# A change to a kernel

A Trainium2 kernel in raw Bass. Each change is traced through the code before it is run; then its result is given, and at the end why.

## The inputs

From the reference program:

~~~python
D_MODEL = 1024
BATCH = 1
SEQ = 1024
DEPTH = 1
GRID_W = 64
CTX_LEN = 256
HEAD_DIM = 64
N_HEADS_A = 8
N_KV_A = 2
GQA_GROUP = N_HEADS_A // N_KV_A
N_HEADS_B = 8
WIDTH_A = N_HEADS_A * HEAD_DIM
WIDTH_KV_A = N_KV_A * HEAD_DIM
WIDTH_B = N_HEADS_B * HEAD_DIM
MIX_WIDTH = WIDTH_A + WIDTH_B
IN_WIDTH = WIDTH_A + 2 * WIDTH_KV_A + 3 * WIDTH_B
WINDOW = 128
BLOCK_A = 128
NA_ROWS = 8
NA_COLS = 16
NA_Q_COLS = 16
NA_K_COLS = 32
N_EXPERTS = 32
TOP_K = 4
D_FF_EXPERT = D_MODEL
SWIGLU_LIMIT = 7.0
SWIGLU_ALPHA = 1.702
MOE_BLOCK = 128
ROPE_BASE = 10000.0
EPS = 1e-6
NEG_INF = -1e30
kernel_name = 'hybrid_window_natten_moe_dit_block'
_drawn_inputs = setup_inputs
def setup_inputs(seed: int = 0) -> dict:
    key = jax.random.key(seed)
    ks = jax.random.split(key, 22)
    f32 = jnp.float32
    def nrm(k, shape, s):
        return jax.random.normal(k, shape, f32) * s
    def gain(k, shape):
        return 1.0 + 0.05 * jax.random.normal(k, shape, f32)
    return {
        'x': nrm(ks[0], (BATCH, SEQ, D_MODEL), 1.0),
        'c': nrm(ks[1], (BATCH, D_MODEL), 1.0),
        'ctx': nrm(ks[2], (BATCH, CTX_LEN, D_MODEL), 1.0),
        'c_ctx': nrm(ks[3], (D_MODEL,), 1.0),
        'w_ada': nrm(ks[4], (DEPTH, D_MODEL, 6 * D_MODEL), 0.5 * D_MODEL ** -0.5),
        'b_ada': nrm(ks[5], (DEPTH, 6 * D_MODEL), 0.01),
        'g_pre_mix': gain(ks[6], (DEPTH, D_MODEL)),
        'g_post_mix': gain(ks[7], (DEPTH, D_MODEL)),
        'g_pre_ffn': gain(ks[8], (DEPTH, D_MODEL)),
        'g_post_ffn': gain(ks[9], (DEPTH, D_MODEL)),
        'w_in': nrm(ks[10], (DEPTH, D_MODEL, IN_WIDTH), D_MODEL ** -0.5),
        'g_grp_a': gain(ks[11], (DEPTH, WIDTH_A)),
        'g_grp_b': gain(ks[12], (DEPTH, WIDTH_B)),
        'sink_a': nrm(ks[13], (DEPTH, N_HEADS_A), 0.5),
        'rpb_b': nrm(ks[14], (DEPTH, N_HEADS_B, 2 * NA_ROWS - 1, 2 * NA_COLS - 1), 0.2),
        'w_out': nrm(ks[15], (DEPTH, MIX_WIDTH, D_MODEL), MIX_WIDTH ** -0.5),
        'w_router': nrm(ks[16], (DEPTH, D_MODEL, N_EXPERTS), D_MODEL ** -0.5),
        'b_router': nrm(ks[17], (DEPTH, N_EXPERTS), 0.01),
        'w_mlp1': nrm(ks[18], (DEPTH, N_EXPERTS, D_MODEL, 2 * D_FF_EXPERT), D_MODEL ** -0.5),
        'b_mlp1': nrm(ks[19], (DEPTH, N_EXPERTS, 2 * D_FF_EXPERT), 0.01),
        'w_mlp2': nrm(ks[20], (DEPTH, N_EXPERTS, D_FF_EXPERT, D_MODEL), D_FF_EXPERT ** -0.5),
        'b_mlp2': nrm(ks[21], (DEPTH, N_EXPERTS, D_MODEL), 0.01),
    }
def setup_inputs(seed=0):
    import zlib
    import numpy as np
    out = dict(_drawn_inputs(seed))
    spreads = {}
    factors = {'g_post_ffn': 3.78,
     'sink_a': 8.0,
     'rpb_b': 2.883,
     'b_router': 3.642,
     'b_mlp1': 8.0,
     'b_mlp2': 8.0}
    for name, (base, spread) in spreads.items():
        noise = np.random.default_rng([zlib.crc32(name.encode()), seed]).standard_normal(out[name].shape)
        drawn = base * np.exp(spread * noise) if base else spread * noise
        out[name] = __import__('jax').numpy.asarray(drawn.astype(out[name].dtype))
    for name, factor in factors.items():
        out[name] = (out[name] * factor).astype(out[name].dtype)
    return out
~~~

## The kernel

This version passes the check below. Parts that the changes do not touch are left out, as marked.

~~~python
import concourse.bass as bass
from concourse import mybir
from contextlib import ExitStack
import numpy as np
F32 = mybir.dt.float32
F32R = mybir.dt.float32r
BF16 = mybir.dt.bfloat16
I32 = mybir.dt.int32
U32 = mybir.dt.uint32
ALU = mybir.AluOpType
ACT = mybir.ActivationFunctionType
AX = mybir.AxisListType
P = 128
D = 1024
KD = D // P
SEQ, CTX = 1024, 256
T = SEQ // P
TC = CTX // P
HD = 64
# ... lines 20 to 25 left out
E, TOPK, FF = 32, 4, 1024
# ... lines 27 to 30 left out
UNIT = 512
# ... lines 32 to 38 left out
HALF = P // 2
PAIR_ROWS = P + HALF
PAIR_STEPS, SINGLE_STEPS = E + 1, 56
PAIR_SLOTS, SINGLE_SLOTS = PAIR_ROWS * PAIR_STEPS, P * SINGLE_STEPS
SLOTS = PAIR_SLOTS + SINGLE_SLOTS
PAIR_AT, SINGLE_AT, PAIR_COUNT, SINGLE_COUNT, TRIPLE_COUNT = 0, P, 2 * P, 2 * P + 1, 2 * P + 2
MIN_PAIRS = 2
CHUNKS = SLOTS // HALF
PAIR_CHUNKS = PAIR_SLOTS // HALF
GROUPS = TOPK * T
# ... lines 49 to 54 left out
THIRDS = ROW_HIGH + GROUPS
IOTA = THIRDS + E
# ... lines 57 to 60 left out
ROUTE_COLS = TRI + 2 * P
# ... lines 62 to 66 left out
def constants():
# ... lines 68 to 108 left out
    table = np.zeros((P, ROUTE_COLS), f)
# ... lines 110 to 128 left out
class Kernel:
    def __init__(self, nc, io):
        self.nc, self.io = nc, io
    def build(self):
        nc, io = self.nc, self.io
        with ExitStack() as ctx:
            self.semaphores = ctx.enter_context(ExitStack())
            self.psum = ctx.enter_context(nc.psum_tensor("psum", [P, 8, 512], F32))
            self.ident = ctx.enter_context(nc.sbuf_tensor("ident", [P, P], F32))
# ... lines 138 to 140 left out
            words = TOPK * T * E // 2
# ... lines 142 to 144 left out
            self.table = ctx.enter_context(nc.sbuf_tensor("step_table", [1, 2 * P + 3], I32))
# ... lines 146 to 153 left out
            self.y_d = dram("y_d", (TOPK * SEQ + P, D))
            with ExitStack() as until_middle:
                self.ring = until_middle.enter_context(nc.sbuf_tensor("ring", [P, 2, KD, UNIT], F32))
                with ExitStack() as until_attention:
                    qkv = lambda name, shape, dt=F32: until_attention.enter_context(nc.sbuf_tensor(name, shape, dt))
# ... lines 159 to 166 left out
            self.bias2 = ctx.enter_context(nc.sbuf_tensor("bias2", [E, D], F32))
            self.weights = ctx.enter_context(nc.sbuf_tensor("weights", [P, T, TOPK], F32))
            self.by_expert = ctx.enter_context(nc.sbuf_tensor("by_expert", [P, T, E], F32))
            self.dve_own = self.semaphores.enter_context(nc.semaphore("dve_own_late"))
            self.wring = ctx.enter_context(nc.sbuf_tensor("wring", [P, RING, KD, UNIT], F32))
# ... lines 172 to 177 stand in the diff
def scope(K, ctx):
    nc = K.nc
    sb = lambda name, shape, dt=F32: ctx.enter_context(nc.sbuf_tensor(name, shape, dt))
    sem = lambda name: K.semaphores.enter_context(nc.semaphore(name))
    return sb, sem
def linker(engine, sem, base=0):
    n = [0]
    def link(ins):
        n[0] += 1
        ins.then_inc(sem, 1)
        engine.wait_ge(sem, base + n[0])
    link.count = n
    return link
def front(K):
    nc, io, ps, ring = K.nc, K.io, K.psum, K.ring
# ... lines 193 to 195 left out
    with ctx:
# ... lines 197 to 257 left out
        LOW, HIGH = slice(HD, P), slice(0, HD)
# ... lines 259 to 267 left out
        def _(sp):
            sp.dma_start(crow[0:8, :], io["c"][0].rearrange("(k p) -> k p", p=P)).then_inc(c_loaded, 16)
            sp.dma_start(crow[8:16, :], io["c_ctx"].rearrange("(k p) -> k p", p=P)).then_inc(c_loaded, 16)
            sp.dma_start(K.ident[:, :], io["k_ident"]).then_inc(c_loaded, 16)
# ... lines 272 to 311 left out
        def _(pool):
# ... lines 313 to 324 left out
            pool.dma_start(K.skew_d.rearrange("q n k -> q (n k)"), io["k_zeros"].to_broadcast([GRID_W, BROWS * BW])).then_inc(skew_zeroed, 16)
# ... lines 326 to 331 left out
        def _(act):
# ... lines 333 to 335 left out
            def mean(t):
# ... lines 337 to 341 left out
                act.activation(stat[:, t, 1:2], stat[:, t, 0:1], ACT.Sqrt, bias=K.eps[:, :], scale=1.0 / D).then_inc(rms_done, 1)
# ... lines 343 to 355 left out
            for g, (u, kind, j, col, part, width) in enumerate(groups):
# ... lines 357 to 361 left out
                if kind in ("qa", "ka") and part < 2:
                    if rope >= 2:
                        act.wait_ge(rope_done, rope - 1)
                    act.activation(raw[:, rope % 2, :], ps[:, bank, :], ACT.Copy, scale=HD ** -0.5 if kind == "qa" else 1.0).then_inc(group_copied, 1)
# ... lines 366 to 378 left out
                act.activation(dst, ps[:, bank, 0:width], ACT.Copy, scale=HD ** -0.5 if kind == "qb" else 1.0).then_inc(group_copied, 1)
        @block.vector
        def _(dve):
            link = linker(dve, dve_own)
            dve.wait_ge(sig_done, 1)
            dve.tensor_tensor(csilu, crow, csig, ALU.mult).then_inc(silu_done, 1)
# ... lines 385 to 387 left out
            def ada(u):
                dve.wait_ge(ada_done, u + 1)
                row = modrow[0:2, u * UNIT:(u + 1) * UNIT]
                dve.tensor_tensor(row, ps[0:2, u % 2, :], row, ALU.add).then_inc(mod_done, 1)
            def scale(t):
                dve.wait_ge(rms_done, t + 1)
                link(dve.reciprocal(stat[:, t, 2:3], stat[:, t, 1:2]))
                dve.tensor_scalar(xin(t), xin(t), stat[:, t, 2:3], None, ALU.mult).then_inc(x_scaled, 1)
# ... lines 396 to 414 left out
            for r in range(2):
                modc = ps[:, 2, 0:32].rearrange("p (n r) -> p r n", r=2)[:, r, :]
                dve.scalar_tensor_tensor(aff[:, r, 0, :], modc[:, 8:16], 1.0, K.colv[:, 32:40], ALU.add, ALU.mult).then_inc(aff_done, 1)
# ... lines 418 to 484 left out
        def _(pe):
            pe.wait_ge(silu_done, 1)
            pe.wait_ge(c_loaded, 48)
            pe.transpose(ps[:, 2, 0:16], csilu, K.ident[0:16, 0:16]).then_inc(ct_done, 1)
# ... lines 489 to 563 left out
def attention(K):
    nc, io, ps, ring = K.nc, K.io, K.psum, K.ring
    w_out = io["w_out"][0].rearrange("(k p) n -> p k n", p=P)
    ctx = ExitStack()
    with ctx:
# ... lines 569 to 573 left out
        S = sb("S", [P, 2, LB + CTX])
# ... lines 575 to 583 left out
        bias_loaded = [sem("bias_loaded0"), sem("bias_loaded1")]
# ... lines 585 to 601 left out
        def _(sp):
# ... lines 603 to 609 left out
            def load_bias(i, part, first):
                sp.wait_ge(bias_free, 2 * i + part + 1)
                for half in range(2):
                    src = K.bias_d.rearrange("q n k -> q (n k)")
                    src = bass.AP(tensor=src.tensor, offset=(first[half] + RPB_R * HEADS * part) * GRID_W, ap=[[BROWS * GRID_W, GRID_W], [RPB_R * GRID_W, HEADS], [1, LB]])
                    sp.dma_start(bias[GRID_W * half:GRID_W * (half + 1), HEADS * part:HEADS * part + HEADS, :], src).then_inc(bias_loaded[part], 16)
# ... lines 616 to 624 left out
            first = first_rows(0)
# ... lines 626 to 628 left out
            with sp.Fori(0, T - 1) as i:
                first = first_rows(i + 1)
# ... lines 631 to 644 left out
        def _(pool):
            pool.memset(zeros[:, :], 0.0).then_inc(zeros_set, 1)
            pool.dma_start(sink[:, :], io["sink_a"].to_broadcast([P, NHA])).then_inc(sink_loaded, 16)
            pool.sem_inc(bias_ready, 2)
            with pool.Fori(0, T) as i:
                pool.wait_ge(mask_b_loaded, 16 * i + 16)
                for part in range(2):
                    pool.wait_ge(bias_loaded[part], 32 * i + 32)
                    rows = bias[:, HEADS * part:HEADS * part + HEADS, :]
                    pool.tensor_tensor(rows, rows, mask_b[:, :].rearrange("p (a n) -> p a n", a=1).to_broadcast([P, HEADS, LB]), ALU.add).then_inc(bias_ready, 1)
# ... lines 655 to 657 left out
        def _(pe):
# ... lines 659 to 679 left out
            with pe.Fori(0, T) as i:
# ... lines 681 to 690 left out
                def values(s):
# ... lines 692 to 700 left out
                    for c in range(chunks):
                        row = (start >> 7) + c if c < local else None
# ... lines 703 to 719 left out
        def _(act):
# ... lines 721 to 723 left out
            def query(first, n, start):
                part, to, heads, source = q_piece(first, n)
                act.activation(qh[to, heads, :], source[part, :, bass.ds(start, P)], ACT.Copy).then_inc(q_high, 1)
# ... lines 727 to 733 left out
            with act.Fori(0, T) as i:
                next_start = act.value_load(tiles[0:1, bass.ds(i * TCOLS + (2 * TCOLS - 1), 1)], min_val=0, max_val=SEQ - P)
                def evacuate(s):
                    act.wait_ge(pt_done, i * NH + s + 1)
                    act.wait_ge(pv_done, i * NH + s + 1)
                    act.activation(PT[:, s % 2, 0:512], ps[:, 4, :], ACT.Copy).then_inc(pt_low, 1)
# ... lines 740 to 756 left out
        def _(dve):
# ... lines 758 to 768 left out
            def mask(s, at, link):
# ... lines 770 to 772 left out
                if s < NHA:
                    link(dve.tensor_tensor_reduce(S[:, s % 2, 0:keys(s)], flat[:, 128:768], mask_a[:, :], 1.0, sink[:, s:s + 1], ALU.add, ALU.max, mx[:, s, 0:1]))
                    dve.tensor_scalar(negm[:, s:s + 1], mx[:, s, 0:1], -1.0, None, ALU.mult).then_inc(s_masked, 1)
                else:
                    dve.tensor_tensor_reduce(S[:, s % 2, 0:LB], flat[:, 0:LB], bias[:, s - NHA, :], 1.0, NEG, ALU.add, ALU.max, mx[:, s, 0:1])
                    link(dve.tensor_tensor_reduce(S[:, s % 2, LB:LB + CTX], flat[:, LB:LB + CTX], zeros[:, :], 1.0, NEG, ALU.add, ALU.max, mx[:, s, 1:2]))
                    dve.tensor_scalar(negm[:, s:s + 1], mx[:, s, 0:1], mx[:, s, 1:2], -1.0, ALU.max, ALU.mult).then_inc(s_masked, 1)
# ... lines 780 to 788 left out
            with dve.Fori(0, T) as i:
# ... lines 790 to 795 left out
                def output(g):
# ... lines 797 to 806 left out
                    dve.tensor_tensor(o[:, g, :].rearrange("p (h d) -> p h d", h=NHA), ps[:, 6 + g, :].rearrange("p (h d) -> p h d", h=NHA), r, ALU.mult).then_inc(o_scaled, 1)
# ... lines 808 to 833 left out
def middle(K):
    nc, io, ps, ring = K.nc, K.io, K.psum, K.ring
    ctx = ExitStack()
    with ctx:
        sb, sem = scope(K, ctx)
        mix, xin = sb("mix", [P, 2, D]), sb("xres", [P, 2, D])
        mix_hi, mix_lo = sb("mix_hi", [P, 2, KD, P], F32R), sb("mix_lo", [P, 2, KD, P], F32R)
        out_hi, out_lo = sb("out_hi", [P, 2, KD, UNIT], F32R), sb("out_lo", [P, 2, KD, UNIT], F32R)
        h2T, h2T2 = sb("h2T", [P, KD, P]), sb("h2T2", [P, KD, P])
# ... lines 843 to 854 stand in the diff
        gate1, scale2, shift2, gain = sb("gate1", [P, D]), sb("scale2", [P, D]), sb("shift2", [P, D]), sb("gain", [P, 2, D])
        w_router, b_router = sb("w_router", [P, KD, E]), sb("b_router", [P, E])
        stat = sb("stat3", [P, T, 6])
        grp = sb("group_stat", [P, T, 3, 2])
        route = sb("route", [P, ROUTE_COLS])
# ... lines 860 to 862 left out
        chosen, before = sb("chosen", [P, T, E], BF16), sb("before", [P, T + 1, E], BF16)
# ... lines 864 to 871 left out
        slotf, sloti, split_i, split_f = sb("slotf", [P, GROUPS]), sb("sloti", [P, GROUPS], I32), sb("split_i", [P, 2, GROUPS], I32), sb("split_f", [P, 2, GROUPS])
        same = sb("same", [P, GROUPS, HALF], BF16)
        passed, ended = sb("passed", [P, 3, E]), sb("ended", [P, 3])
        pairs, triples, rest = sb("pairs", [1, 2]), sb("triples", [1, 2]), sb("rest", [1, 2])
        column = sb("column", [P, 2])
        rowf, spare = sb("rowf", [P, CHUNKS]), sb("spare", [P, CHUNKS])
        high = sb("high", [P, CHUNKS])
# ... lines 879 to 882 left out
        xr_loaded = [sem("xr_loaded0"), sem("xr_loaded1")]
        stored = [sem("stored0"), sem("stored1")]
        mt_done, mt_copied, proj_done, x1_done, h2_done, h2_shifted = (sem(n) for n in ("mt_done", "mt_copied", "proj_done", "x1_done", "h2_done", "h2_shifted"))
# ... lines 886 to 896 stand in the diff
        TABS = 3
        h2ts = [h2T, h2T2]
        w_high, w_low, mt_high, braw_loaded = sem("w_high"), sem("w_low"), sem("mt_high"), sem("braw_loaded")
        block = ctx.enter_context(nc.Block())
# ... lines 901 to 915 left out
        def _(pool):
            for dst, src in ((gate1, K.mod_d[0:1, 2 * D:3 * D]), (shift2, K.mod_d[0:1, 3 * D:4 * D]), (scale2, K.mod_d[0:1, 4 * D:5 * D])):
                pool.dma_start(dst[:, :], src.to_broadcast([P, D])).then_inc(rows_loaded, 16)
            pool.dma_start(gain[:, 0, :], io["g_post_mix"].to_broadcast([P, D])).then_inc(rows_loaded, 16)
            pool.dma_start(gain[:, 1, :], io["g_pre_ffn"].to_broadcast([P, D])).then_inc(rows_loaded, 16)
            pool.dma_start(w_router[:, :, :], io["w_router"][0].rearrange("(k p) n -> p k n", p=P)).then_inc(tabs_loaded, 16)
            pool.dma_start(b_router[:, :], io["b_router"].to_broadcast([P, E])).then_inc(tabs_loaded, 16)
            pool.dma_start(route[:, :], io["k_route"]).then_inc(tabs_loaded, 16)
            pool.wait_ge(w_low, 2 * KD)
            for part in range(3):
                rows = slice(E * part, E * part + E)
                pool.dma_start(braw[rows, :], io["b_mlp1"][0]).then_inc(braw_loaded, 16)
# ... lines 928 to 934 stand in the diff
            pool.wait_ge(tabs_loaded, 16 * TABS)
            for s in range(2):
                pool.wait_ge(stored[s], 32 * (T // 2))
        @block.tensor
        def _(pe):
            def to_columns(t):
# ... lines 941 to 945 left out
                for k in range(KD):
                    last = pe.transpose(ps[:, k // 4, (k % 4) * P:(k % 4 + 1) * P], mix[:, t % 2, k * P:(k + 1) * P], K.ident[:, :])
# ... lines 948 to 961 left out
            def route(t):
                pe.wait_ge(h2_shifted, t + 1)
# ... lines 964 to 977 left out
            for t in range(T):
# ... lines 979 to 982 left out
                route(t)
            pe.wait_ge(found, CHOSEN)
# ... lines 985 to 988 left out
            pe.matmul(ps[:, 7, 0:T * E], ones, flat(before[:, 0:T, :]), start=False, stop=True).then_inc(located, 1)
            pe.wait_ge(found, SPREAD)
            pe.matmul(ps[:, 6, 0:6 * E], triones[0:E, 1, :], spread[:, :, :].rearrange("p a n -> p (a n)"), start=True, stop=True).then_inc(located, 1)
            def locate(g):
# ... lines 993 to 1011 stand in the diff
            link = linker(act, act_own)
            def copy_h2(t):
                act.wait_ge(h2t_done, t + 1)
                if t >= 2:
                    act.wait_ge(logit_done, t - 1)
                act.activation(h2ts[t % 2][:, :, :].rearrange("p k n -> p (k n)"), ps[:, 0:2, :].rearrange("p b n -> p (b n)"), ACT.Copy).then_inc(h2t_copied, 1)
            def group_root(t):
# ... lines 1019 to 1021 left out
                act.activation(grp[:, t, 1, :], grp[:, t, 0, :], ACT.Sqrt, bias=K.eps[:, :], scale=1.0 / GROUP).then_inc(group_rms, 1)
            def weights_high(n):
                for k in range(KD):
                    act.activation(out_hi[:, n, k, :], ring[:, n, k, :], ACT.Copy, scale=K.colv[:, 40 + k:41 + k]).then_inc(w_high, 1)
            def mix_high(t):
# ... lines 1027 to 1029 left out
                act.activation(mix_hi[:, t % 2, :, :].rearrange("p k n -> p (k n)"), ps[:, 0:2, :].rearrange("p b n -> p (b n)"), ACT.Copy).then_inc(mt_high, 1)
# ... lines 1031 to 1035 left out
            for t in range(T):
# ... lines 1037 to 1043 left out
                act.activation(stat[:, t, 1:2], stat[:, t, 0:1], ACT.Sqrt, bias=K.eps[:, :], scale=1.0 / D).then_inc(rms1_done, 1)
# ... lines 1045 to 1048 left out
                act.activation(stat[:, t, 4:5], stat[:, t, 3:4], ACT.Sqrt, bias=K.eps[:, :], scale=1.0 / D).then_inc(rms2_done, 1)
            copy_h2(T - 1)
            act.wait_ge(found, SLOTTED)
            for g in range(ON_ACT):
                last = act.activation(apart[:, g, :], route[:, IOTA:IOTA + CHUNKS], ACT.Abs, scale=-1.0, bias=split_f[:, 0, ON_VECTOR + g:ON_VECTOR + g + 1])
            link(last)
            act.wait_ge(found, SAME)
            act.activation(place[:, :, 1, :], same[:, :, :], ACT.Copy, scale=route[:, ROW_LOW:ROW_LOW + 1]).then_inc(placed, 1)
# ... lines 1057 to 1063 stand in the diff
            def scale_mix(t):
                dve.wait_ge(group_rms, t + 1)
                link(dve.reciprocal(grp[:, t, 2, :], grp[:, t, 1, :]))
                for g in range(2):
                    rows = mix[:, t % 2, g * GROUP:(g + 1) * GROUP]
                    last = dve.tensor_scalar(rows, rows, grp[:, t, 2, g:g + 1], None, ALU.mult)
# ... lines 1070 to 1075 left out
            def weights_low(n):
                for k in range(KD):
                    dve.wait_ge(w_high, KD * n + k + 1)
                    dve.scalar_tensor_tensor(out_lo[:, n, k, :], ring[:, n, k, :], K.colv[:, 40 + k:41 + k], out_hi[:, n, k, :].bitcast(F32), ALU.mult, ALU.subtract).then_inc(w_low, 1)
# ... lines 1080 to 1087 left out
            row = lambda x: x.rearrange("p (a n) -> p a n", a=1)
# ... lines 1089 to 1114 left out
            link(dve.tensor_copy(triones[:, :, :].rearrange("p a n -> p (a n)"), route[:, TRI:TRI + 2 * P]))
            link(dve.memset(before[:, 0, :], 0.0))
            dve.memset(high[HALF:P, CHUNKS - 1:CHUNKS], 0.0)
            link(dve.memset(rowf[HALF:P, CHUNKS - 1:CHUNKS], 0.0))
            for t in range(T):
# ... lines 1120 to 1129 left out
                link(dve.scalar_tensor_tensor(x1[:, s, :], ps[:, 2 + 2 * s:4 + 2 * s, :].rearrange("p b n -> p (b n)"), stat[:, t, 2:3], gate1[:, :], ALU.mult, ALU.mult))
                dve.wait_ge(xr_loaded[s], 16 * (t // 2 + 1))
                dve.tensor_tensor(x1[:, s, :], x1[:, s, :], xin[:, s, :], ALU.add).then_inc(x1_done, 1)
# ... lines 1133 to 1138 stand in the diff
                    split_bias(t - 2)
            choose(T - 1).then_inc(found, 1)
            dve.wait_ge(located, RANKED)
            link(dve.tensor_copy(count[:, :], ps[0:E, 7, T * E:T * E + 1]))
            link(dve.tensor_scalar(above[:, 0, :], route[0:E, ABOVE:ABOVE + HALVES], count[:, :], None, ALU.is_lt))
            link(dve.tensor_tensor(parts[:, :, :], above[:, :, :].to_broadcast([E, 3, HALVES]), route[0:E, STEPS:STEPS + 3 * HALVES].rearrange("p (a n) -> p a n", a=3), ALU.mult))
            link(dve.tensor_reduce(steps[:, :], parts[:, :, :], AX.X, ALU.add))
            for kind in range(3):
                last = dve.tensor_scalar(spread[:, kind, :], route[0:E, UPTO:UPTO + 2 * E], steps[:, kind:kind + 1], None, ALU.mult)
            last.then_inc(found, 1)
            dve.wait_ge(located, STARTED)
            link(dve.tensor_tensor(fits[:, :], route[:, THIRDS:THIRDS + E], ps[:, 6, 3 * E - 1:3 * E].to_broadcast([P, E]), ALU.is_le))
# ... lines 1151 to 1163 left out
            link(dve.scalar_tensor_tensor(jump[:, :], first_at[:, :], float(P), at_rows[:, 0, :], ALU.mult, ALU.subtract))
            link(dve.tensor_scalar(jump[:, :], jump[:, :], float(PAIR_SLOTS), None, ALU.add))
            rank = ps[:, 7, 0:T * E].rearrange("p (t e) -> p t e", e=E)
            link(dve.tensor_tensor(shifted[:, :, :], rank, wide(limit[:, :]), ALU.is_ge))
            link(dve.tensor_tensor(shifted[:, :, :], shifted[:, :, :], wide(jump[:, :]), ALU.mult))
            link(dve.tensor_tensor(base[:, :, :], rank, wide(at_rows[:, 1, :]), ALU.add))
            link(dve.tensor_tensor(base[:, :, :], base[:, :, :], shifted[:, :, :], ALU.add))
            every = base[:, :, :].rearrange("p (a t) e -> p a (t e)", a=1).to_broadcast([P, TOPK, T * E])
            link(dve.tensor_tensor(prod[:, :, :, :].rearrange("p k t e -> p k (t e)"), K.pick[:, :, :, :].rearrange("p k t e -> p k (t e)"), every, ALU.mult))
# ... lines 1173 to 1175 left out
            link(dve.tensor_scalar(split_i[:, 1, :], sloti[:, :], HALF - 1, None, ALU.bitwise_and))
            dve.tensor_copy(split_f[:, :, :], split_i[:, :, :]).then_inc(found, 1)
            dve.wait_ge(found, SLOTTED)
            group = lambda x, n: x.rearrange("p (g a) -> p g a", a=1).to_broadcast([P, x.shape[1], n])
# ... lines 1180 to 1188 stand in the diff
            link(dve.tensor_reduce(ended[:, :], passed[:, :, :], AX.X, ALU.add))
            link(dve.scalar_tensor_tensor(ended[:, 1:2], ended[:, 1:2], later[:, :], ended[:, 2:3], ALU.add, ALU.add))
            dve.tensor_scalar(column[:, 0:2], ended[:, 0:2], float(E - 1), None, ALU.min).then_inc(found, 1)
            link(dve.tensor_scalar(pairs[:, 0:1], at[0:1, 0, E - 1:E], float(MIN_PAIRS), None, ALU.max))
            dve.tensor_tensor(rest[:, 0:1], at[0:1, 2, E - 1:E], pairs[:, 0:1], ALU.subtract)
            link(dve.tensor_tensor(triples[:, 0:1], pairs[:, 0:1], halves[0:1, :], ALU.min))
            link(dve.tensor_scalar(pairs[:, 1:2], pairs[:, 0:1], -1.0, None, ALU.add))
            link(dve.scalar_tensor_tensor(rest[:, 1:2], rest[:, 0:1], -2.0, pairs[:, 1:2], ALU.add, ALU.min))
            link(dve.tensor_tensor(triples[:, 1:2], triples[:, 0:1], rest[:, 1:2], ALU.min))
# ... lines 1198 to 1209 stand in the diff
SINGLE, PAIR, TRIPLE = 1, 2, 3
class Step:
    def __init__(self, kind, s, p, h):
# ... lines 1213 to 1228 left out
def experts(K):
    nc, io, ps = K.nc, K.io, K.psum
    w1 = io["w_mlp1"][0].rearrange("e (k p) n -> e p k n", p=P)
    w2 = io["w_mlp2"][0].rearrange("e (k p) n -> e p k n", p=P)
    CH = 2
# ... lines 1234 to 1238 left out
    with ctx:
        sb = lambda name, shape, dt=F32: ctx.enter_context(nc.sbuf_tensor(f"{name}_x", shape, dt))
        sem = lambda name: K.semaphores.enter_context(nc.semaphore(f"{name}_x"))
# ... lines 1242 to 1255 left out
        bias_loaded = sem("bias_loaded")
        w_loaded = [[sem(f"w_loaded{r}_{c}") for c in range(CH)] for r in range(RING)]
# ... lines 1258 to 1298 left out
        def wait_loaded(engine, st, u, c):
            engine.wait_ge(w_loaded[u % RING][c], 16 * ((NU // RING) * st.passes + u // RING + 1))
# ... lines 1301 to 1315 left out
        def _(sp):
# ... lines 1317 to 1329 left out
            first = Step(SINGLE, 0, 0, 0)
# ... lines 1331 to 1350 left out
            sp.dma_start(K.gate2[:, :], K.mod_d[0:1, 5 * D:6 * D].to_broadcast([P, D])).then_inc(K.late_loaded, 16)
            sp.dma_start(K.gain2[:, :], io["g_post_ffn"].to_broadcast([P, D])).then_inc(K.late_loaded, 16)
        @block.gpsimd
        def _(pool):
            counts = step_counts(pool)
            def slots(table, st):
                if st.kind == SINGLE:
                    at = nc.s_assert_within(st.s + counts[0], 1, SINGLE_STEPS - 1, skip_runtime_bounds_check_because="the singles and shorts of all experts are fewer than SINGLE_STEPS")
                    return table[:, bass.ds(2 * at + PAIR_CHUNKS, 1)]
                return table[:, bass.ds(3 * st.p, 2 * RMAX)].rearrange("p (r two) -> p r two", two=2)[:, :, 0]
# ... lines 1361 to 1364 left out
            first = Step(SINGLE, 0, 0, 0)
            pool.tensor_copy(token[:, 0:1], slots(K.token_of, first)).then_inc(gate_open, 1)
            pool.wait_ge(gate_open, 1)
            gather(first)
# ... lines 1369 to 1375 stand in the diff
            def body(st, kind):
                ahead = 2 if kind else 0
                pool.wait_ge(gate_open, 4 * st.steps + 2)
# ... lines 1379 to 1394 left out
                gate()
                for r in range(st.R):
                    rows = rows_in(st, r)
# ... lines 1398 to 1404 stand in the diff
            def piece(u, c):
                k = slice(KC * c, KC * (c + 1))
                act.activation(w_hi[:, u % HI, k, :], ring[:, u % RING, k, :], ACT.Copy).then_inc(hi_done, 1)
            def rows(st, r):
                act.wait_ge(xt_done, st.blocks + r + 1)
                here = ps[:, 6:8, :].rearrange("p b (k n) -> p (b k) n", n=P)
                if r == 0:
                    act.activation(x_hi[:, :, :].rearrange("p k n -> p (k n)"), ps[:, 6:8, :].rearrange("p b n -> p (b n)"), ACT.Copy).then_inc(xhi_done, 1)
                elif st.kind == PAIR:
                    act.activation(x_both[:, :, 0, 0:HALF], here[:, :, 0:HALF], ACT.Copy).then_inc(xhi_done, 1)
                else:
                    act.activation(x_both[:, :, :, 0:HALF], here.rearrange("p k (a n) -> p k a n", a=2), ACT.Copy).then_inc(xhi_done, 1)
            def other_part(st, n, r, bank):
# ... lines 1418 to 1421 left out
                if r == 1:
                    act.activation(low_part[0:HALF, slot, :], ps[HALF:P, bank, :], ACT.Copy).then_inc(low_copied, 1)
                else:
                    act.activation(low_part[HALF:P, slot, :], ps[0:HALF, bank, :], ACT.Copy).then_inc(low_copied, 1)
            def gate(st, j):
# ... lines 1427 to 1434 left out
                act.activation(sig[rows, j % 2, :], gates.rearrange("p (j two) -> p j two", two=2)[:, :, 0], ACT.Silu, scale=ALPHA).then_inc(sig_done, 1)
            def columns(st, j):
# ... lines 1437 to 1439 left out
                if r == 0:
                    act.activation(a_hi[:, 2 * n:2 * n + 2, :].rearrange("p k n -> p (k n)"), here, ACT.Copy, scale=1.0 / ALPHA).then_inc(ahi_done, 1)
                elif st.kind == PAIR:
                    act.activation(a_both[:, 2 * n:2 * n + 2, 0, 0:HALF], here.rearrange("p (k n) -> p k n", n=P)[:, :, 0:HALF], ACT.Copy, scale=1.0 / ALPHA).then_inc(ahi_done, 1)
                else:
                    act.activation(a_both[:, 2 * n:2 * n + 2, :, 0:HALF], here.rearrange("p (k a n) -> p k a n", a=2, n=HALF), ACT.Copy, scale=1.0 / ALPHA).then_inc(ahi_done, 1)
            def output(st, n):
# ... lines 1447 to 1450 left out
                act.activation(y[:, 0, h * UNIT:(h + 1) * UNIT], ps[:, down_bank(st, h, 0), :], ACT.Copy).then_inc(y_copied, 1)
            def ahead(st, nxt, u, c):
                at = (st, u) if u < st.units else (nxt, u - st.units)
                if at[0]:
                    wait_loaded(act, *at, c)
                    piece(at[1], c)
            def bank_of(st, n, r):
                return up_bank(st, n, r) if n < UP else down_bank(st, n - UP, r)
# ... lines 1459 to 1469 stand in the diff
                        gate(st, n - 1)
                    if n > UP:
                        output(st, n - 1)
# ... lines 1473 to 1528 left out
        def _(dve):
            counts = step_counts(dve)
            dve.sem_inc(lo_done, RING * CH)
# ... lines 1532 to 1534 left out
            dve.memset(xg[HALF:P, 1, :], 0.0).then_inc(unused_set, 1)
            dve.memset(sel_up[:, 1:3, HALF:P], 0.0).then_inc(sel_set, 1)
            link = linker(dve, K.dve_own)
            dve.tensor_tensor(expd[:, :, :], K.top[:, :, 0:TOPK], K.top[:, :, 0:1].to_broadcast([P, T, TOPK]), ALU.subtract).then_inc(weighed, 1)
# ... lines 1539 to 1547 left out
            def piece(st, u, c):
                k = slice(KC * c, KC * (c + 1))
                dve.wait_ge(hi_done, CH * (NU * st.passes + u) + c + 1)
                dve.tensor_tensor(w_lo[:, u % LO, k, :], ring[:, u % RING, k, :], w_hi[:, u % HI, k, :].bitcast(F32), ALU.subtract).then_inc(lo_done, 1)
            def rows(st, r):
# ... lines 1553 to 1557 left out
                elif st.kind == PAIR:
                    dve.tensor_tensor(x_both[:, :, 0, HALF:P], here[:, :, 0:HALF], x_both[:, :, 0, 0:HALF].bitcast(F32), ALU.subtract).then_inc(x_ready, 1)
                else:
                    dve.tensor_tensor(x_both[:, :, :, HALF:P], here.rearrange("p k (a n) -> p k a n", a=2), x_both[:, :, :, 0:HALF].bitcast(F32), ALU.subtract).then_inc(x_ready, 1)
# ... lines 1562 to 1571 left out
            def half_gate(st, n):
# ... lines 1573 to 1581 left out
                dve.scalar_tensor_tensor(act_o[rows, s, :], sig[rows, s, :], GATE_LIMIT, lin[rows, s, :], ALU.min, ALU.mult).then_inc(act_done, 1)
# ... lines 1583 to 1594 left out
            def gate(st, j):
# ... lines 1596 to 1603 left out
                dve.scalar_tensor_tensor(act_o[:, s, :], sig[:, s, :], GATE_LIMIT, lin[:, s, :], ALU.min, ALU.mult).then_inc(act_done, 1)
            def columns(st, j):
# ... lines 1606 to 1609 left out
                if r == 0:
                    dve.scalar_tensor_tensor(a_lo[:, k, :].rearrange("p k n -> p (k n)"), here, 1.0 / ALPHA,
                                             a_hi[:, k, :].bitcast(F32).rearrange("p k n -> p (k n)"), ALU.mult, ALU.subtract).then_inc(a_ready, 1)
                elif st.kind == PAIR:
                    dve.scalar_tensor_tensor(a_both[:, k, 0, HALF:P], here.rearrange("p (k n) -> p k n", n=P)[:, :, 0:HALF], 1.0 / ALPHA,
                                             a_both[:, k, 0, 0:HALF].bitcast(F32), ALU.mult, ALU.subtract).then_inc(a_ready, 1)
                else:
                    dve.scalar_tensor_tensor(a_both[:, k, :, HALF:P], here.rearrange("p (k a n) -> p k a n", a=2, n=HALF), 1.0 / ALPHA,
                                             a_both[:, k, :, 0:HALF].bitcast(F32), ALU.mult, ALU.subtract).then_inc(a_ready, 1)
            def select(st, chosen):
                for which, e in enumerate(chosen[1:] if st.kind == TRIPLE else ()):
                    dve.tensor_copy(sel_up[:, 2 + which, 0:HALF], onehot[:, bass.ds(e, 1)].to_broadcast([96, HALF]))
                col = onehot[:, bass.ds(chosen[0], 1)]
                if st.R == 2:
                    dve.tensor_copy(sel_up[:, 1, 0:HALF], col.to_broadcast([96, HALF]))
                dve.tensor_copy(sel_up[:, 0, :], col.to_broadcast([96, P])).then_inc(sel_up_ready, 1)
            def ahead(st, nxt, u, c):
                at = (st, u) if u < st.units else (nxt, u - st.units)
                if at[0]:
# ... lines 1629 to 1639 stand in the diff
                    if 1 <= n <= UP:
                        gate(st, n - 1)
                    if nxt or n + 1 < NU:
# ... lines 1643 to 1704 left out
        def _(pe):
# ... lines 1706 to 1721 left out
            def product(st, n, r, bank, hi, lo, both, nxt):
# ... lines 1723 to 1728 left out
                for c in range(CH):
# ... lines 1730 to 1733 left out
                    if r != 1:
                        pe.wait_ge(lo_done, CH * (NU * st.passes + u) + c + 1 + RING * CH)
# ... lines 1736 to 1750 left out
            first = Step(SINGLE, 0, 0, 0)
# ... lines 1752 to 1781 left out
def combine(K):
    nc, io = K.nc, K.io
    ctx = ExitStack()
    with ctx:
# ... lines 1786 to 1797 left out
        ps = K.psum
        row_loaded = [[sem(f"row_loaded5_{s}_{k}") for k in range(TOPK)] for s in range(2)]
# ... lines 1800 to 1805 left out
        def _(sp):
            for t in range(T):
                for k in LATER:
                    if t >= 2:
                        sp.wait_ge(row_summed, (TOPK - ON_PE) * (t - 2) + k - ON_PE + 1)
# ... lines 1811 to 1842 left out
        def _(act):
            link = linker(act, act_own)
            def diagonals(t):
                if t >= 2:
                    act.wait_ge(row_summed, (TOPK - ON_PE) * (t - 1))
# ... lines 1848 to 1853 left out
            act.activation(byT[:, :, :].rearrange("p t n -> p (t n)"), ps[0:E, 0:2, :].rearrange("p b n -> p (b n)"), ACT.Copy).then_inc(by_copied, 1)
            for t in range(T):
# ... lines 1856 to 1859 left out
                act.activation(stat[:, t, 1:2], stat[:, t, 0:1], ACT.Sqrt, bias=K.eps[:, :], scale=1.0 / D).then_inc(rms_done, 1)
        @block.vector
        def _(dve):
            link = linker(dve, K.dve_own, K.dve_owned)
            def add(t):
                s = t % 2
                dve.wait_ge(row_summed, (TOPK - ON_PE) * (t + 1))
                for k in range(ON_PE):
                    dve.wait_ge(row_loaded[s][k], 16 * (t // 2 + 1))
                    sofar = acc[:, s, :] if k else ps[:, 2 + 2 * (t % 3):4 + 2 * (t % 3), :].rearrange("p b n -> p (b n)")
                    dve.scalar_tensor_tensor(acc[:, s, :], yg[:, s, k, :], weights[:, t, k:k + 1], sofar, ALU.mult, ALU.add).then_inc(row_taken, 1)
# ... lines 1871 to 1893 left out
    arrays, io = {}, {}
# ... lines 1895 to 1899 left out
        io[name] = nc.dram_tensor("in_" + name, a.shape, mybir.dt.from_np(a.dtype), kind="ExternalInput").ap()
# ... lines 1901 to 1904 left out
~~~

## The check

Each version is built for the chip and then run in the instruction-level simulator with its race detector on. The run must end, and the outputs must be finite and agree with the reference within bounds. A version can fail by a data race, a semaphore race, a deadlock, NaN or inf, wrong values, a read of memory that it has not written, or a refusal by the build. The simulator fills memory that was never written with NaN and refuses most reads of bytes that still belong to an earlier tile.

## Change 1, to the kernel above

~~~diff
--- before.py
+++ after.py
@@ -172,6 +172,7 @@
             words = self.wring[:, :, :, :].rearrange("p r k n -> p (r k n)")
             self.x1_rows = words[:, 0:T * D].rearrange("p (t d) -> p t d", d=D)
             self.gate2, self.gain2 = (words[:, (T + n) * D:(T + n + 1) * D] for n in range(2))
+            self.bias2_loaded = self.semaphores.enter_context(nc.semaphore("bias2_loaded"))
             self.late_loaded = self.semaphores.enter_context(nc.semaphore("late_loaded"))
             experts(self)
             combine(self)
@@ -843,12 +844,13 @@
         words = ring[:, :, :, :].rearrange("p a k n -> p (a k n)")
         braw, brest = (words[0:96, 2 * FF * n:2 * FF * (n + 1)] for n in range(2))
         bpart = words[0:96, 4 * FF:5 * FF].bitcast(BF16)
-        WHERE_W, PLACE_W, APART_W, PROD_W = GROUPS * CHUNKS // 2, GROUPS * HALF, 8 * CHUNKS, TOPK * T * E
+        ON_ACT = 12
+        WHERE_W, PLACE_W, APART_W, PROD_W = GROUPS * CHUNKS // 2, GROUPS * HALF, ON_ACT * CHUNKS // 2, TOPK * T * E
         edges = [0, WHERE_W, WHERE_W + PLACE_W, WHERE_W + PLACE_W + APART_W, WHERE_W + PLACE_W + APART_W + PROD_W]
         assert edges[-1] <= 2 * KD * UNIT
         where = words[:, edges[0]:edges[1]].bitcast(BF16).rearrange("p (g n) -> p g n", n=CHUNKS)
         place = words[:, edges[1]:edges[2]].bitcast(BF16).rearrange("p (g a n) -> p g a n", a=2, n=HALF)
-        apart = words[:, edges[2]:edges[3]].rearrange("p (g n) -> p g n", n=CHUNKS)
+        apart = words[:, edges[2]:edges[3]].bitcast(BF16).rearrange("p (g n) -> p g n", n=CHUNKS)
         prod = words[:, edges[3]:edges[4]].rearrange("p (k t e) -> p k t e", k=TOPK, t=T)
         x1, h2 = sb("x1", [P, 2, D]), sb("h2", [P, 2, D])
         squares = sb("squares3", [P, D])
@@ -886,11 +888,12 @@
         h2t_done, h2t_copied, logit_done, rms1_done, rms2_done = (sem(n) for n in ("h2t_done", "h2t_copied", "logit_done", "rms1_done", "rms2b_done"))
         logit_read = sem("logit_read")
         found, placed, located = sem("found"), sem("placed"), sem("located")
-        CHOSEN, SPREAD, SLOTTED, SAME, PLACED_HIGH, WHERE, COLUMNS = 1, 2, 3, 4, 5, 6, 8
+        WHERE_PARTS = 4
+        CHOSEN, SPREAD, SLOTTED, SAME, PLACED_HIGH, WHERE, COLUMNS = 1, 2, 3, 4, 5, 6, 6 + WHERE_PARTS
         PLACED_LOW, WHERE_ACT, HIGH = 1, 2, 3
-        RANKED, STARTED, TURNED, RECORDED = 1, 2, 3, 4
-        ON_ACT = 8
+        RANKED, STARTED, RECORDED, TURNED = 1, 2, 3, 4
         ON_VECTOR = GROUPS - ON_ACT
+        PART = ON_VECTOR // WHERE_PARTS
         dve_own, act_own = sem("dve_own3"), sem("act_own3")
         group_rms, mix_scaled = sem("group_rms"), sem("mix_scaled")
         GROUP = NHA * HD
@@ -928,7 +931,8 @@
             pool.wait_ge(rows_loaded, 80)
             for t in range(T):
                 pool.wait_ge(h2_done, t + 1)
-                pool.tensor_tensor(h2[:, t % 2, :], h2[:, t % 2, :], shift2[:, :], ALU.add).then_inc(h2_shifted, 1)
+                if t + 1 < T:
+                    pool.tensor_tensor(h2[:, t % 2, :], h2[:, t % 2, :], shift2[:, :], ALU.add).then_inc(h2_shifted, 1)
                 pool.dma_start(K.x1_d[t * P:(t + 1) * P, :], x1[:, t % 2, :]).then_inc(stored[t % 2], 16)
                 pool.wait_ge(h2_shifted, t + 1)
                 pool.dma_start(K.h2_d[t * P:(t + 1) * P, :], h2[:, t % 2, :]).then_inc(stored[t % 2], 16)
@@ -993,19 +997,19 @@
                 pe.matmul(ps[:, 0, 0:CHUNKS], place[:, g, :, :].rearrange("p a n -> p (a n)"), where[:, g, :], start=(g == 0), stop=(g == GROUPS - 1))
             pe.wait_ge(placed, PLACED_LOW)
             pe.wait_ge(found, PLACED_HIGH)
-            for part in range(2):
+            for part in range(WHERE_PARTS):
                 pe.wait_ge(found, WHERE + part)
-                for g in range(part * ON_VECTOR // 2, (part + 1) * ON_VECTOR // 2):
+                for g in range(part * PART, (part + 1) * PART):
                     locate(g)
-            pe.wait_ge(found, COLUMNS)
-            for j in range(2):
-                last = pe.matmul(ps[0:1, 1, j * P:(j + 1) * P], column[:, j:j + 1], K.ident[:, :], start=True, stop=True)
-            last.then_inc(located, 1)
             pe.wait_ge(placed, WHERE_ACT)
             for g in range(ON_VECTOR, GROUPS):
                 last = None if g + 1 < GROUPS else pe.matmul(ps[:, 0, 0:CHUNKS], place[:, g, :, :].rearrange("p a n -> p (a n)"), where[:, g, :], start=False, stop=True)
                 if last is None:
                     locate(g)
+            last.then_inc(located, 1)
+            pe.wait_ge(found, COLUMNS)
+            for j in range(2):
+                last = pe.matmul(ps[0:1, 1, j * P:(j + 1) * P], column[:, j:j + 1], K.ident[:, :], start=True, stop=True)
             last.then_inc(located, 1)
         @block.scalar
         def _(act):
@@ -1057,7 +1061,6 @@
             act.activation(where[:, ON_VECTOR:GROUPS, :], apart[:, :, :], ACT.Relu, scale=-1.0, bias=route[:, TRI + P:TRI + P + 1]).then_inc(placed, 1)
             act.wait_ge(located, RECORDED)
             act.activation(high[0:HALF, :], ps[0:HALF, 0, 0:CHUNKS], ACT.Copy, scale=float(HALF)).then_inc(placed, 1)
-            act.activation(high[HALF:P, 0:CHUNKS - 1], ps[0:HALF, 0, 1:CHUNKS], ACT.Copy, scale=float(HALF)).then_inc(placed, 1)
         @block.vector
         def _(dve):
             link = linker(dve, dve_own)
@@ -1133,6 +1136,9 @@
                 dve.wait_ge(rms2_done, t + 1)
                 link(dve.reciprocal(stat[:, t, 5:6], stat[:, t, 4:5]))
                 dve.scalar_tensor_tensor(h2[:, s, :], x1[:, s, :], stat[:, t, 5:6], scale2[:, :], ALU.mult, ALU.mult).then_inc(h2_done, 1)
+                if t == T - 1:
+                    dve.wait_ge(h2_done, T)
+                    dve.tensor_tensor(h2[:, s, :], h2[:, s, :], shift2[:, :], ALU.add).then_inc(h2_shifted, 1)
                 if t:
                     link(choose(t - 1))
                 if t in (2, 3, 4):
@@ -1180,9 +1186,9 @@
             dve.tensor_tensor(same[:, :, :], row(route[:, IOTA:IOTA + HALF]).to_broadcast([P, GROUPS, HALF]), group(split_f[:, 1, :], HALF), ALU.is_equal).then_inc(found, 1)
             dve.wait_ge(found, SAME)
             dve.tensor_tensor(place[:, :, 0, :], same[:, :, :], group(route[:, ROW_HIGH:ROW_HIGH + GROUPS], HALF), ALU.mult).then_inc(found, 1)
-            for part in range(2):
-                some = slice(part * ON_VECTOR // 2, (part + 1) * ON_VECTOR // 2)
-                dve.tensor_tensor(where[:, some, :], row(route[:, IOTA:IOTA + CHUNKS]).to_broadcast([P, ON_VECTOR // 2, CHUNKS]), group(split_f[:, 0, some], CHUNKS), ALU.is_equal).then_inc(found, 1)
+            for part in range(WHERE_PARTS):
+                some = slice(part * PART, (part + 1) * PART)
+                dve.tensor_tensor(where[:, some, :], row(route[:, IOTA:IOTA + CHUNKS]).to_broadcast([P, PART, CHUNKS]), group(split_f[:, 0, some], CHUNKS), ALU.is_equal).then_inc(found, 1)
             now = route[:, TURN_NOW:TURN_NOW + 1]
             link(dve.tensor_tensor(passed[:, :, :], at[:, 0:6:2, :], now.rearrange("p (a n) -> p a n", a=1).to_broadcast([P, 3, E]), ALU.is_le))
             dve.tensor_scalar(later[:, :], now, halves[:, :], -float(E), ALU.is_ge, ALU.mult)
@@ -1198,12 +1204,14 @@
             dve.tensor_copy(K.table[:, TRIPLE_COUNT:TRIPLE_COUNT + 1], triples[:, 1:2])
             dve.tensor_copy(K.table[:, PAIR_COUNT:PAIR_COUNT + 1], pairs[:, 0:1])
             dve.scalar_tensor_tensor(K.table[:, SINGLE_COUNT:SINGLE_COUNT + 1], at[0:1, 2, E - 1:E], -1.0, triples[:, 1:2], ALU.add, ALU.subtract)
+            dve.wait_ge(located, RECORDED)
+            link(dve.tensor_scalar(high[HALF:P, 0:CHUNKS - 1], ps[0:HALF, 0, 1:CHUNKS], float(HALF), None, ALU.mult))
+            link(dve.tensor_tensor(rowf[HALF:P, 0:CHUNKS - 1], high[HALF:P, 0:CHUNKS - 1], ps[HALF:P, 0, 1:CHUNKS], ALU.add))
+            dve.wait_ge(placed, HIGH)
+            link(dve.tensor_tensor(rowf[0:HALF, :], high[0:HALF, :], ps[HALF:P, 0, 0:CHUNKS], ALU.add))
+            link(dve.tensor_copy(rowf[HALF:P, 2:3 * E:3], rowf[HALF:P, PAIR_CHUNKS - 1:PAIR_CHUNKS - 1 + 2 * E:2]))
             dve.wait_ge(located, TURNED)
             dve.tensor_copy(K.table[:, 0:2 * P], ps[0:1, 1, 0:2 * P])
-            dve.wait_ge(placed, HIGH + 1)
-            dve.tensor_tensor(rowf[0:HALF, :], high[0:HALF, :], ps[HALF:P, 0, 0:CHUNKS], ALU.add)
-            link(dve.tensor_tensor(rowf[HALF:P, 0:CHUNKS - 1], high[HALF:P, 0:CHUNKS - 1], ps[HALF:P, 0, 1:CHUNKS], ALU.add))
-            link(dve.tensor_copy(rowf[HALF:P, 2:3 * E:3], rowf[HALF:P, PAIR_CHUNKS - 1:PAIR_CHUNKS - 1 + 2 * E:2]))
             link(dve.tensor_scalar(spare[:, :], rowf[:, :], 0.0, route[:, SPARE:SPARE + 1], ALU.is_equal, ALU.mult))
             link(dve.scalar_tensor_tensor(K.row_of[:, :], rowf[:, :], -1.0, spare[:, :], ALU.add, ALU.add))
             dve.tensor_scalar(K.token_of[:, :], K.row_of[:, :], SEQ - 1, None, ALU.bitwise_and)
@@ -1369,7 +1377,7 @@
             pool.memset(poolgate[:, :], 0.0).then_inc(gate_open, 1)
             pool.dma_start(onehot[:, :], io["k_onehot"]).then_inc(bias_loaded, 16)
             pool.dma_start(btab[:, :], K.btab_d).then_inc(bias_loaded, 16)
-            pool.dma_start(K.bias2[:, :], io["b_mlp2"][0]).then_inc(bias_loaded, 16)
+            pool.dma_start(K.bias2[:, :], io["b_mlp2"][0]).then_inc(K.bias2_loaded, 16)
             pool.dma_start(K.y_d[TOPK * SEQ:TOPK * SEQ + 1, 0:2], K.ident[0:1, 0:2]).then_inc(y_stored, 16)
             def gate():
                 pool.tensor_tensor(poolgate[:, 1:2], poolgate[:, 0:1], poolgate[:, 0:1], ALU.add).then_inc(gate_open, 1)
@@ -1398,7 +1406,7 @@
                     pool.indirect_dma_start(K.y_d, bass.IndirectOffsetOnAxis(ap=y_row[rows, r:r + 1], axis=0), y[rows, r, :], None).then_inc(y_stored, 16)
             last = program(counts, pool, body)
             pool.wait_ge(y_stored, 16 * last.blocks + 32)
-            pool.wait_ge(bias_loaded, 48)
+            pool.wait_ge(K.bias2_loaded, 16)
         @block.scalar
         def _(act):
             counts = step_counts(act)
@@ -1459,11 +1467,13 @@
             act.wait_ge(weighed, 1)
             act.activation(exps[:, :, :], expd[:, :, :], ACT.Exp).then_inc(weighed, 1)
             first = Step(SINGLE, 0, 0, 0)
+            for c in range(CH):
+                wait_loaded(act, first, 0, c)
+                piece(0, c)
             rows(first, 0)
-            for u in range(2):
-                for c in range(CH):
-                    wait_loaded(act, first, u, c)
-                    piece(u, c)
+            for c in range(CH):
+                wait_loaded(act, first, 1, c)
+                piece(1, c)
             def single(st, nxt):
                 for n in range(NU):
                     if 1 <= n <= UP:
@@ -1629,11 +1639,12 @@
                     piece(*at, c)
             K.dve_owned = link.count[0]
             first = Step(SINGLE, 0, 0, 0)
+            piece(first, 0, 0)
             rows(first, 0)
-            dve.wait_ge(bias_loaded, 48)
+            dve.wait_ge(bias_loaded, 32)
             dve.wait_ge(sel_set, 1)
             select(first, experts_of(dve, first, counts[0]))
-            for c in range(CH):
+            for c in range(1, CH):
                 piece(first, 0, c)
             def single(st, nxt, chosen):
                 for n in range(NU):
~~~

### Trace

1. Hunks in order.
 - `build`: a new semaphore `bias2_loaded`.
 - `middle` layout: `ON_ACT` 8 to 12, `apart` becomes BF16, and the edges of `prod` in `ring` move.
 - Constants: `WHERE_PARTS = 4`, `COLUMNS = 10`, `PART`; RECORDED and TURNED swap.
 - Pool: the shift of tile 7 goes away.
 - PE: four where parts; the column matmuls into bank 1 follow the record matmuls into bank 0.
 - ACT: the second `high` copy is removed.
 - DVE: the shift of tile 7, four where parts, a `high` multiply from bank 0, and the table copy later.
 - `experts`: `bias_loaded` counts 32, `bias2` has its own semaphore, and ACT and DVE do weight pieces before `rows(first, 0)`.

2. Layout. PAIR_SLOTS = 192*33 = 6336 and SINGLE_SLOTS = 128*56 = 7168, so SLOTS = 13504. CHUNKS = 211, PAIR_CHUNKS = 99, GROUPS = 32. WHERE_W = 3376, PLACE_W = 2048, APART_W = 12*211//2 = 1266, PROD_W = 1024. The edges are 0, 3376, 5424, 6690, 7714, below the asserted 8192. `apart` holds 2532 BF16 elements, exactly 12*211, so the rearrange fits. `ON_ACT` is defined before its first use. Does the moved `prod` meet `bpart`? `bpart` ends at word 5120 and `prod` starts at 6690, so it does not.

3. Is BF16 exact in `apart`? The values are |chunk - iota|, integers up to 210. BF16 holds integers up to 256 exactly. The Relu of 1 minus that gives 1 on a match and 0 elsewhere. ACT computes in fp32, and there is no accumulator output. The values are unchanged.

4. Counts on `found`. SAME = 4, `place` gives 5, the four `where` writes give 6, 7, 8 and 9, and `column` gives 10 = COLUMNS. ON_VECTOR = 20 and PART = 5: the slices are 0:5, 5:10, 10:15, 15:20, and both DVE and PE use the same bounds. The broadcast shape is [P, 5, 211] on both sides. PE waits 6 + part before groups 5*part to 5*part+4. ACT writes groups 20 to 31 with split columns 20 to 31. Every group is written before PE reads it.

5. Counts on `located`. RANKED 1 and STARTED 2 stay. The matmul of group 31, `stop=True`, gives 3 = RECORDED, and the second column matmul gives 4 = TURNED. Does the column matmul's `start=True` clear bits of the record group? It writes bank 1 while the record lies in bank 0, and the Trainium skill's PSUM page limits the zero region to the bank of the output. It also runs after the record group. Could a cycle arise? DVE reaches `column` before its wait for RECORDED, PE waits COLUMNS after issuing RECORDED, and DVE waits TURNED last. No cycle.

6. The tile 7 shift. DVE writes `h2[:, 1, :]`, increments `h2_done` to 8, waits `h2_done >= T`, adds `shift2`, and increments `h2_shifted` to 8. The wait covers the same-engine read after write. Pool skips its add at t = 7, starts the x1 store, waits `h2_shifted >= 8`, and then stores h2. At t = 0 and t = 3 Pool still shifts as before. There is one shift per tile, and no double add.

7. Could the DVE increment of `h2_shifted` come before Pool's seventh, letting PE's wait for 7 pass early? `route(6)` on PE waits `h2_shifted >= 7`. ACT's `copy_h2` waits `h2t_done`. The ACT loop ends with the `rms2_done` line, directly followed by `copy_h2(T - 1)`, so copies 0 to 6 are due inside the loop and ahead of its last line. Their exact place is left out. The eighth `rms2_done` then follows `h2t_done` of tile 6, and DVE waits `rms2_done >= 8` before its addition. That chain orders Pool's increment 7 before DVE's increment 8. It also carries Pool's `rows_loaded >= 80`, so `shift2` is present for DVE. Closed, subject to the omitted position.

8. The end of routing. DVE waits RECORDED and reads `ps[0:HALF, 0, 1:CHUNKS]` into `high[HALF:P, 0:CHUNKS - 1]`. Each operand spans 64 partitions and 210 columns. Column 210 keeps its earlier memset to 0. The next add reads `high[HALF:P]` and PSUM 64:128, one PSUM input, behind a link. Then `placed >= 3` covers ACT's `high[0:HALF]`: PLACED_LOW 1, WHERE_ACT 2, HIGH 3. No printed wait for the removed value 4 remains. The copy into columns 2:96:3 reads 98, 100, and so on after both adds are linked, and `spare` follows that link. ACT and DVE write disjoint partitions of `high`.

9. Do ACT and DVE meet in PSUM bank 0? ACT also waits only RECORDED, and then reads `ps[0:HALF, 0, 0:CHUNKS]`. DVE's multiply reads the same quadrants 0 and 1 with nothing between the two; before, DVE waited `HIGH + 1` first. The Trainium skill's PSUM page names read against read on one bank and quadrant as a collision on the chip. The order on hardware is thus unsafe. In memory terms both are reads of finished data: PE's last write is ordered before both by RECORDED, PE then writes only bank 1, and no value can change between the reads. Whether the simulator's detector counts two reads as a conflict is not shown. This stays the open risk.

10. The table copy. `K.table[:, 0:2 * P]` now follows TURNED and is written after the count columns, which are other columns. PE's write of bank 1 is ordered by that wait. `spare` and `row_of` do not read `K.table`.

11. `experts` loads. `onehot` and `btab` give 32 on `bias_loaded`; DVE waits 32 before `select`, which is the full count of both DMAs. `bias2` goes to `K.bias2_loaded`, and Pool waits 16 at its end, before `combine`. The semaphore exists before `experts(self)`. Both printed waits for 48 were changed; any other waiter lies in lines left out.

12. Piece order. ACT does pieces (0,0) and (0,1), then `rows`, then (1,0) and (1,1). `hi_done` still runs 1, 2, 3, 4 in the order of u and c. DVE does piece (0,0) waiting `hi_done >= 1`, then `rows`, then (0,1) waiting 2; `lo_done` keeps its order. ACT's pieces wait only for `w_loaded` from SP. ACT does not wait for DVE between these, and DVE's `rows` waits for ACT's later copy of the rows. No cycle shows.

13. Weighing. Counts, bounds, exactness and shift order close. The riskiest new access is DVE's read of `ps[0:HALF, 0, 1:CHUNKS]` beside ACT's read. It is a chip hazard by the skill page, but `dve.wait_ge(located, RECORDED)` closes every write-to-read pair, and two reads conflict only if the detector models read collisions. A pass is forecast narrowly, with a bank conflict as the main alternative.

Verdict before the run: it passes the check (chance of passing: 60 in 100).

### Result

The version failed with a data race.

~~~text
PsumBankConflict: PSUM bank conflict (core 0): Activation READ(psum) and the earlier DVE READ(psum) both use PSUM bank 0, partitions 0-31, and nothing orders them: the earlier instruction is DVE instruction #1325 and engine Activation is only synchronized with DVE instructions through #1310.
Prior Instruction I-4929 : DVE TensorScalarPtr wait:S[located]>=3 out=[dt.float32@high_set+13504:[[211, 64], [1, 210]]] in=[dt.float32@psum_set+1:[[4096, 64], [1, 210]], 64] op0=AluOpType.mult reverse0=False op1=AluOpType.bypass reverse1=False apply_transpose=False is_tensor_scalar_addr=False is_scalar_tensor_tensor=False is_tensor_tensor_scan=False negate_second_output=False  update:S[dve_own3]++1
Current Instruction I-4475 : ACT Activation wait:S[located]>=3 out=[dt.float32@high_set:[[211, 64], [1, 211]]] in=[dt.float32@psum_set:[[4096, 64], [1, 211]], 0, 64, 0] func=ActivationFunctionType.Copy  update:S[placed]++1
~~~

## Trying a fix

Step 9 found it: DVE #1325, the `high` multiply, and ACT's copy I-4475 both wait only `located>=3` and read PSUM bank 0, here partitions 0-31. A repair can order one read after the other; `placed >= HIGH`, which ACT already signals, does so before DVE's multiply.

~~~diff
--- before.py
+++ after.py
@@ -1206,7 +1206,7 @@
             dve.scalar_tensor_tensor(K.table[:, SINGLE_COUNT:SINGLE_COUNT + 1], at[0:1, 2, E - 1:E], -1.0, triples[:, 1:2], ALU.add, ALU.subtract)
             dve.wait_ge(located, RECORDED)
+            dve.wait_ge(placed, HIGH)
             link(dve.tensor_scalar(high[HALF:P, 0:CHUNKS - 1], ps[0:HALF, 0, 1:CHUNKS], float(HALF), None, ALU.mult))
             link(dve.tensor_tensor(rowf[HALF:P, 0:CHUNKS - 1], high[HALF:P, 0:CHUNKS - 1], ps[HALF:P, 0, 1:CHUNKS], ALU.add))
-            dve.wait_ge(placed, HIGH)
             link(dve.tensor_tensor(rowf[0:HALF, :], high[0:HALF, :], ps[HALF:P, 0, 0:CHUNKS], ALU.add))
             link(dve.tensor_copy(rowf[HALF:P, 2:3 * E:3], rowf[HALF:P, PAIR_CHUNKS - 1:PAIR_CHUNKS - 1 + 2 * E:2]))
~~~

ACT's third increment of `placed` comes when its bank 0 copy completes, so every DVE read of that bank now follows it. ACT needs only `located >= 3`, which PE gives without waiting for these DVE lines, so no cycle arises. Bank 1 is read by DVE alone after TURNED. The remaining risk is a fault that the first one hid, in the tile 7 shift or a left-out waiter on `bias_loaded`; it weighs little. Chance of passing: 87 in 100.

The patched version passed the check.

The run confirms that waiting for `placed >= HIGH` before the multiply removes the conflict and that no second fault fails the check; the patched version was not run on a chip. It cures the fault and keeps the multiply on DVE. It gives up only the overlap of the multiply, and of the linked add behind it, with ACT's copy. Holding ACT's copy behind the multiply would be another place to mend.

## Why change 1 failed

The rule that decides is that two engines using one PSUM bank and the same 32 partitions need an order between them, reads included. The Trainium skill's PSUM page measures a ScalarE read with a VectorE read raising `PSUM_COLLISION`, mostly with wrong data, so the failing version could also go wrong on a chip. Before the change, both copies ran in order on ACT and DVE first waited for `HIGH + 1`.

The trace in hindsight. Step 9 found the pair and then let it go: "Whether the simulator's detector counts two reads as a conflict is not shown." It called the order unsafe on hardware, yet let finished, unchanging data count toward a pass. The PSUM page counts reads against reads, and that alone was ground to forecast a failure. Step 13 repeats the error: that the wait "closes every write-to-read pair" is true, but it leaves the read pair open.

Step 9 also quotes the old guard, `HIGH + 1`, so the lost protection was in view. Step 8 judged `placed >= 3` only as cover for `high[0:HALF]`. In the failing version that wait comes after DVE's first two reads of bank 0 and orders neither. The second of those, the add into `rowf[HALF:P, 0:CHUNKS - 1]`, reads partitions 64 to 127, other quadrants than ACT's read, so that one is no conflict. The sums in steps 2, 4 and 5 recount correctly.

To carry over. When a PSUM read moves to another engine, check that a wait orders it against every other engine's access to that bank and quadrant, reads included; a shared wait on the producer orders neither reader against the other.
